# A change to a kernel

A Trainium2 kernel in Tile. Each change is traced through the code before it is run; then its result is given, and at the end why.

## The inputs

From the reference program:

~~~python
D_MODEL = 1024
BATCH = 1
SEQ = 256
DEPTH = 1
CHUNK = 64
Q_BLOCK = 128
HG_HEADS = 8
HG_DK = 128
HG_DV = D_MODEL // HG_HEADS
HG_KW = HG_HEADS * HG_DK
HG_VW = HG_HEADS * HG_DV
FOX_HEADS = 8
FOX_DH = 128
FOX_W = FOX_HEADS * FOX_DH
MEM_LEN = 256
MEM_HEADS = 4
MEM_DH = D_MODEL // MEM_HEADS
D_FF = 2816
N_BRANCH = 2
EPS = 1e-6
IN_SPLITS = [HG_KW, HG_KW, HG_VW, HG_VW, FOX_W, FOX_W, FOX_W, FOX_HEADS, N_BRANCH * D_MODEL]
IN_COLS = sum(IN_SPLITS)
IN_OFFSETS = list(np.cumsum(IN_SPLITS)[:-1])
kernel_name = "hgrn2_fox_macaron_sandwich_hybrid"
_drawn_inputs = setup_inputs
def setup_inputs(seed: int = 0) -> dict:
    key = jax.random.key(seed)
    ks = iter(jax.random.split(key, 40))
    f32 = jnp.float32
    def w(shape, fan_in):
        return jax.random.normal(next(ks), shape, f32) * (fan_in ** -0.5)
    def gain(shape):
        return 1.0 + 0.05 * jax.random.normal(next(ks), shape, f32)
    L, D = DEPTH, D_MODEL
    return {
        "x": jax.random.normal(next(ks), (BATCH, SEQ, D), f32),
        "mem": jax.random.normal(next(ks), (BATCH, MEM_LEN, D), f32),
        "ffn1_pre_g": gain((L, D)),
        "ffn1_w_in": w((L, D, 2 * D_FF), D),
        "ffn1_w_down": w((L, D_FF, D), D_FF),
        "ffn1_post_g": gain((L, D)),
        "mix_pre_g": gain((L, D)),
        "w_in": w((L, D, IN_COLS), D),
        "hg_lb_logits": 0.5 * jax.random.normal(next(ks), (L + 1, HG_HEADS, HG_DK), f32),
        "hg_norm_g": gain((L, HG_VW)),
        "fox_f_bias": 1.0 + 0.5 * jax.random.normal(next(ks), (L, FOX_HEADS), f32),
        "w_branch_a": w((L, HG_VW, D), HG_VW),
        "w_branch_b": w((L, FOX_W, D), FOX_W),
        "b_gate": 0.02 * jax.random.normal(next(ks), (L, N_BRANCH * D), f32),
        "w_out": w((L, D, D), D),
        "mix_post_g": gain((L, D)),
        "mem_pre_g": gain((L, D)),
        "mem_kv_g": gain((L, D)),
        "w_mq": w((L, D, D), D),
        "w_mkv": w((L, D, 2 * D), D),
        "w_mo": w((L, D, D), D),
        "mem_post_g": gain((L, D)),
        "ffn2_pre_g": gain((L, D)),
        "ffn2_w_in": w((L, D, 2 * D_FF), D),
        "ffn2_w_down": w((L, D_FF, D), D_FF),
        "ffn2_post_g": gain((L, D)),
    }
def setup_inputs(seed=0):
    import zlib
    import numpy as np
    out = dict(_drawn_inputs(seed))
    spreads = {}
    factors = {'b_gate': 8.0, 'ffn2_pre_g': 2.951, 'ffn2_post_g': 4.199}
    for name, (base, spread) in spreads.items():
        noise = np.random.default_rng([zlib.crc32(name.encode()), seed]).standard_normal(out[name].shape)
        drawn = base * np.exp(spread * noise) if base else spread * noise
        out[name] = __import__('jax').numpy.asarray(drawn.astype(out[name].dtype))
    for name, factor in factors.items():
        out[name] = (out[name] * factor).astype(out[name].dtype)
    return out
~~~

## The kernel

This version passes the check below. Parts that the changes do not touch are left out, as marked.

~~~python
import math
from contextlib import ExitStack, contextmanager
import concourse.bass as bass
import concourse.tile as tile
from concourse import mybir
from concourse.masks import make_identity
from concourse._compat import with_exitstack
F32 = mybir.dt.float32
F32R = mybir.dt.float32r
I32 = mybir.dt.int32
AF = mybir.ActivationFunctionType
ALU = mybir.AluOpType
AX = mybir.AxisListType
P = 128
D = 1024
T = 256
KB = D // P
D_FF = 2816
FC = 256
GF = 344
NFF = D_FF // FC
EPS = 1e-6
SC_RSTD = 0.375
BIG = 1e30
LEVELS = (0, 1, 2, 4, 8, 16, 32)
STAG = 3
L_ACT = 21
L_F1 = 24
L_IA = 36
L_WO = 28
L_MK = 108
L_MO = 21
L_F2 = 44
L_OA = 20
F_T = (8, 26)
F_O = (27, 42)
L_Y = 16
M_O = (24, 36)
R_AT = (18, 52, 86, 120, 160, 206, 252, 298, 344)
WARM = 8
X_AT = 11
QUADS_1 = (5, 8)
QUADS_2 = (3, 5, 7, 9)
PLAN = {("i_a", 0): 1, ("f_a", 0): 1, ("f_a", 1): 1, ("q_a", 0): 1, ("q_a", 1): 1, ("q_b", 0): 1, ("q_b", 1): 1, ("gates", 1): 1, ("gates", 2): 1, ("br_a", 0): 1, ("br_b", 0): 1, ("br_a", 1): 1, ("br_b", 1): 1, ("w_out", 0): 1, ("mk", 3): 1, ("mq", 1): 1}
_ORDER = [
    ("f1_in", 4 * NFF), ("f1_dn", 2 * NFF),
    ("q_a", 8), ("f_a", 8), ("i_a", 8), ("q_b", 8), ("k_b", 8), ("v_b", 8),
    ("gates", 16), ("br_a", 8), ("br_b", 8), ("w_out", 8),
    ("mk", 8), ("mv", 8), ("mq", 8), ("mo", 8),
    ("f2_in", 4 * NFF), ("f2_dn", 2 * NFF),
]
_AT = {}
_n = 0
for _name, _cnt in _ORDER:
    _AT[_name] = _n
    _n += _cnt
N_UNITS = _n
@with_exitstack
def block_kernel(ctx: ExitStack, tc: tile.TileContext, wts, head_in, gf_in, x_in, mem_in, memT_in, cols, rows, fbias, masks, out):
    nc = tc.nc
    V, S, G, PE = nc.vector, nc.scalar, nc.gpsimd, nc.tensor
    cp = ctx.enter_context(tc.tile_pool(name="consts", bufs=1))
    wp = ctx.enter_context(tc.tile_pool(name="weights", bufs=4))
    mp = ctx.enter_context(tc.tile_pool(name="data", bufs=21))
    sp = ctx.enter_context(tc.tile_pool(name="small", bufs=8))
    dp = ctx.enter_context(tc.tile_pool(name="dram", bufs=1, space=bass.MemoryType.DRAM))
    pp = ctx.enter_context(tc.tile_pool(name="psum", bufs=2, space=bass.MemoryType.PSUM))
    log = []
    def MM(*args, **kw):
        log.append(PE.matmul(*args, **kw).ins)
    @contextmanager
    def after(i):
        with tc.high_priority(), tc.issue_after(log[min(i, len(log) - 1)]):
            yield
    count = [0]
    def nm(s):
        count[0] += 1
        return f"{s}_{count[0]}"
    def m4(shape, dt=F32, n="m"):
        return mp.tile(shape, dt, tag="m4", name=nm(n))
    def s1(n=1, dt=F32, name="s"):
        return sp.tile([P, n], dt, tag=f"s{n}", name=nm(name), bufs=16)
    def acc():
        return pp.tile([P, 512], F32, tag="acc", name=nm("acc"), bufs=4)
    def mm():
        return pp.tile([P, 512], F32, tag="mm", name=nm("mm"), bufs=2)
    def trp():
        return pp.tile([P, 512], F32, tag="tr", name=nm("tr"), bufs=2)
    cache = {}
    loads = []
    def parts_of():
        return [wp.tile([P, D], F32R, tag=t, name=nm(t), bufs=8) for t in ("hi", "lo")]
    def load_split(src, n=512):
        raw = wp.tile([P, D], F32, tag="raw", name=nm("raw"), bufs=4)
        hi, lo = parts_of()
        r, h, l = raw, hi, lo
        if n < 512:
            r, h, l = (p.rearrange("p (k n) -> p k n", k=2)[:, :, :n] for p in (raw, hi, lo))
        loads.append(nc.sync.dma_start(r, src).ins)
        S.copy(h, r)
        V.tensor_tensor(out=l, in0=r, in1=h.bitcast(F32), op=ALU.subtract)
        return hi, lo
    def unit(name, i):
        u = _AT[name] + i
        if u not in cache:
            cache[u] = load_split(wts[u - 4])
        return cache[u]
    def chunk(name, c):
        return [unit(name, 4 * c + i) for i in range(4)]
    def blk(units, kb, n=512):
        hi, lo = units[kb // 2]
        o = (kb % 2) * 512
        return hi[:, o : o + n], lo[:, o : o + n]
    def split(hi, lo, src):
        S.copy(hi, src)
        V.tensor_tensor(out=lo, in0=src, in1=hi.bitcast(F32), op=ALU.subtract)
    class Pair:
        def __init__(self, n=2):
            self.h, self.l = [], []
            for _ in range(n):
                self.more()
        def more(self):
            self.h.append(m4([P, 4, T], F32R, "hT"))
            self.l.append(m4([P, 4, T], F32R, "lT"))
        def hi(self, kb, a=0, b=T):
            return self.h[kb // 4][:, kb % 4, a:b]
        def lo(self, kb, a=0, b=T):
            return self.l[kb // 4][:, kb % 4, a:b]
    def proj_tok(ps, X, units, h, n=512):
        a, b = h * P, h * P + P
        for kb in range(KB):
            wh, wl = blk(units, kb, n)
            MM(ps, X.hi(kb, a, b), wh, start=(kb == 0), stop=False)
            MM(ps, X.hi(kb, a, b), wl, start=False, stop=False)
            MM(ps, X.lo(kb, a, b), wh, start=False, stop=(kb == KB - 1))
    def proj_col(ps, X, units, cb):
        a, b = cb * P, cb * P + P
        for kb in range(KB):
            wh, wl = blk(units, kb)
            MM(ps, wh[:, a:b], X.hi(kb), start=(kb == 0), stop=False)
            MM(ps, wh[:, a:b], X.lo(kb), start=False, stop=False)
            MM(ps, wl[:, a:b], X.hi(kb), start=False, stop=(kb == KB - 1))
    def proj_col2(X, units, cbs):
        ps = mm()
        for j, cb in enumerate(cbs):
            proj_col(ps[:, j * T : (j + 1) * T], X, units, cb)
        return ps.rearrange("p (c t) -> p c t", c=2)
    def bc(a, shape, dim):
        return a.unsqueeze(dim).to_broadcast(shape)
    ones = cp.tile([P, P], F32, name="ones")
    V.memset(ones, 1.0)
    ident = cp.tile([P, P], F32, name="ident")
    make_identity(nc, ident)
    warm = s1(name="warm")
    xs = cp.tile([P, 2, D], F32, name="xs")
    cols_s = cp.tile([P, 64], F32, name="cols_s")
    fb_s = cp.tile([8, 1], F32, name="fb_s")
    masks_s = cp.tile([P, len(LEVELS), 64], I32, name="masks_s")
    junk = cp.tile([P, 512], F32, name="junk")
    G_F1, G_MIX, G_MEM, G_KV, G_F2, G_HG, C_LB = 0, 8, 16, 24, 32, 40, 48
    def rstd_of(s, scaled=True):
# ... lines 162 to 174 left out
        V.scalar_tensor_tensor(out=y, in0=w, scalar=80.0, in1=z, op0=ALU.add, op1=ALU.mult)
        if not scaled:
            return y
        r = s1(name="rstd")
        V.tensor_scalar(out=r, in0=y, scalar1=-SC_RSTD, scalar2=None, op0=ALU.mult)
        return r
    def ssq(dst, src):
        S.activation(junk[:, : src.shape[-1]], src, AF.Square, accum_out=dst)
    def rstd_x(src):
        s = s1(2, name="ss2")
        for j in range(2):
            ssq(s[:, j : j + 1], src[j])
        return rstd_of(s)
    def x_halves(h):
        return [xs[:, h, 0:512], xs[:, h, 512:]]
    def row_of(r2):
        ps = trp()
        for h in range(2):
            dg = sp.tile([P, P], F32, tag="diag", name=nm("diag"), bufs=2)
            V.tensor_scalar(out=dg, in0=ident, scalar1=r2[h], scalar2=None, op0=ALU.mult)
            MM(ps[:, h * P : (h + 1) * P], ones, dg, start=True, stop=True)
        row = sp.tile([P, T], F32, tag="row", name=nm("row"), bufs=2)
        S.copy(row, ps[:, :T])
        return row
    def gain_split(X, kb, src, g, a=0, b=T, first=False):
        gs = cols_s[:, g + kb : g + kb + 1] if isinstance(g, int) else g
        if first:
            V.tensor_scalar(out=X.hi(kb, a, b), in0=src, scalar1=gs, scalar2=None, op0=ALU.mult)
        else:
            S.activation(X.hi(kb, a, b), src, AF.Copy, scale=gs)
        V.scalar_tensor_tensor(out=X.lo(kb, a, b), in0=src, scalar=gs, in1=X.hi(kb, a, b).bitcast(F32), op0=ALU.mult, op1=ALU.subtract)
    def mixed(X, r):
# ... lines 207 to 211 left out
        N = Pair()
# ... lines 213 to 216 left out
        def form(o, x, y, op):
            for q in range(2):
                V.tensor_tensor(out=o[:, 2 * q : 2 * q + 2], in0=x(q), in1=y(q), op=op)
        def of(t):
            return lambda q: t[:, 2 * q : 2 * q + 2]
        def block(h, j):
            return lambda q: full[q][:, :, h * P : h * P + P].rearrange("p (k e) t -> p k e t", e=2)[:, :, j]
# ... lines 224 to 233 left out
    def to_T(X, src, h, g, qs=(0, 1)):
        for q in qs:
            ps = trp()
            for j in range(4):
                kb = 4 * q + j
                PE.transpose(ps[:, j * P : (j + 1) * P], src(kb), ident)
            for j in range(4):
                gain_split(X, 4 * q + j, ps[:, j * P : (j + 1) * P], g, h * P, h * P + P)
    def x_blocks(h):
        return lambda kb: xs[:, h, kb * P : (kb + 1) * P]
    def score_psum():
        return [p[:, a * T : (a + 1) * T] for p in (acc(), acc()) for a in range(2)]
    def load_row(i):
        r = m4([P, D], n="grow")
        nc.sync.dma_start(r, rows[i].partition_broadcast(P))
        return r
    def post(ps, h, grow, factor=1.0, store=False):
        s = s1(2, name="ss2")
        ts = []
        for j in range(2):
            ssq(s[:, j : j + 1], ps[j])
            t = sp.tile([P, 512], F32, tag="z2", name=nm("post"), bufs=3)
# ... lines 256 to 262 left out
    def post_last(ps, h, grow, factor):
        s = s1(2, name="ss2")
        ts = []
        for j in range(2):
# ... lines 267 to 275 left out
            t = sp.tile([P, 512], F32, tag="z2", name=nm("post"), bufs=3)
# ... lines 277 to 293 left out
    def ffn(w_in, w_dn, X, r2, n_tok, i_row, quads, sums, first_half, second_half=None):
# ... lines 295 to 297 left out
        def flush(n):
            if late:
                c = late.pop(0)
                tr = trp()
                trv = tr.rearrange("p (j t) -> p j t", j=2)
                with after(n):
                    for h in range(2):
                        for j in range(2):
                            PE.transpose(trv[:, j, h * P : (h + 1) * P], ats[c, h][:, j * P : (j + 1) * P], ident)
                    split(acts[c][:, 0], acts[c][:, 1], trv)
        mix = []
        def flush_half(c, h, n):
            trv = trp().rearrange("p (j t) -> p j t", j=2)[:, :, :P]
            hs = slice(h * P, h * P + P)
            with after(n):
                for j in range(2):
                    PE.transpose(trv[:, j], ats[c, h][:, j * P : (j + 1) * P], ident)
                split(acts[c][:, 0, :, hs], acts[c][:, 1, :, hs], trv)
        def act_evac(ps, c, h):
            sg = sp.tile([P, FC], F32, tag="c1", name=nm("sg"), bufs=7)
            if mix:
                silu = S.activation(sg, ps[:, :FC], AF.Silu)
            else:
                silu = S.activation(sg, ps[:, :FC], AF.Silu, scale=r2[h])
            if c == NFF - 1 and (c, 1 - h) in ats and not first_half:
                with tc.issue_after(silu.ins):
                    S.activation(warm, ones[:, 0:1], AF.Sqrt)
            a = sp.tile([P, FC], F32, tag="c1", name=nm("at"), bufs=7)
# ... lines 326 to 332 left out
        def quad(c, n_down):
# ... lines 334 to 336 left out
            def two(src):
                hi, lo = (p.rearrange("p (i n) -> p i n", i=2) for p in parts_of())
                split(hi, lo, src)
                return [(hi[:, i], lo[:, i]) for i in range(2)]
            B11, B21 = [], []
            if sums:
# ... lines 343 to 346 left out
                def sum_of(k):
                    W = wp.tile([P, 2, D], F32, tag="wide", name=nm("wide"), bufs=2)
                    for q in range(2):
                        loads.append(nc.sync.dma_start(W[:, q], sums[c][(0, 3, 2, 1)[k], q]).ins)
                    return two(W[:, 0].rearrange("p (i n) -> p i n", i=2)) + two(W[:, 1].rearrange("p (i n) -> p i n", i=2))
                def lower():
                    out = []
                    for q in range(2):
                        u = _AT[w_in] + 4 * c + 2 * q
                        raw = wp.tile([P, D], F32, tag="raw", name=nm("raw"), bufs=4).rearrange("p (i n) -> p i n", i=2)
                        loads.append(nc.sync.dma_start(raw, wts[u : u + 2, :, 512:].rearrange("i p n -> p i n")).ins)
                        out += two(raw)
                    return out
                summed = None
            else:
                wide, made = [], [[], [], []]
                for q in range(2):
                    W = wp.tile([P, 2, 2, 512], F32, tag="wide", name=nm("wide"), bufs=2)
                    raws = []
                    for i in range(2):
                        u = _AT[w_in] + 4 * c + 2 * q + i
                        raw = wp.tile([P, D], F32, tag="raw", name=nm("raw"), bufs=4)
# ... lines 369 to 384 left out
                def sum_of(k):
                    if k != 2:
                        t = made[min(k, 2)]
                        return two(t[0]) + two(t[1])
                    out = []
                    for W in wide:
                        V.tensor_tensor(out=W[:, :, 0], in0=W[:, :, 0], in1=W[:, :, 1], op=ALU.add)
                        out += two(W[:, :, 0])
                    return out
                def lower():
                    return two(wide[0][:, :, 1]) + two(wide[1][:, :, 1])
            T1 = sum_of(0)
            def X(h, j):
                hs = slice(h * P, h * P + P)
                return lambda i: (N.hi(2 * i + j)[:, hs], N.lo(2 * i + j)[:, hs])
            def F(h, l):
                return lambda i: (h[:, i], l[:, i])
            def prod(ps, A, B, i, start, stop=False):
                (ah, al), (bh, bl) = A(i), B[i]
                MM(ps, ah, bh, start=start and i == 0, stop=False, skip_group_check=True)
                MM(ps, ah, bl, start=False, stop=False, skip_group_check=True)
                MM(ps, al, bh, start=False, stop=i == 3, skip_group_check=True)
            def prods(ps, A, B, start, stop=False):
                for i in range(4):
                    prod(ps, A, B, i, start, stop)
            def keep(ps):
                t = sp.tile([P, 512], F32, tag="z2", name=nm("keep"), bufs=3)
                S.copy(t, ps)
                return t
            last = c == NFF - 2
            b1, b2, b3 = mm(), mm(), trp()
            n = len(log)
            for i in range(4):
                prod(b1, X(0, 0), B11, i, True)
                prod(b3, X(0, 1), B21, i, True, True)
            if len(late) == 2:
                flush(n + 4)
                flush(n + L_ACT)
            elif sums:
                flush(n + L_ACT)
            else:
                with tc.issue_after(summed):
                    flush(n + L_ACT)
            p1 = keep(b1)
# ... lines 429 to 433 left out
            w = keep(b1)
            n = len(log)
            down(n_down, 1)
            if last:
                flush_half(c, 0, n)
            T3 = sum_of(2)
# ... lines 440 to 442 left out
            act_evac(v, c + 1, 1)
            n = len(log)
            down(n_down + 1, 0)
            def fourth_product():
                prods(b1, X(1, 1), sum_of(3), False, True)
                act_evac(b1, c, 1)
            def third_product():
                prods(b2, F(s4h, s4l), lower(), False, True)
                V.tensor_tensor(out=w, in0=b2, in1=w, op=ALU.subtract)
                act_evac(w, c + 1, 0)
            down(n_down + 1, 1)
            if last:
                flush_half(c + 1, 1, n + L_ACT)
            if first_half:
                fourth_product()
                third_product()
            else:
                third_product()
                n = len(log)
                fourth_product()
            if last:
                flush_half(c + 1, 0, n + 12)
        def act_tok(c, h):
            ps = mm()
            proj_tok(ps, X, chunk(w_in, c), h)
            act_evac(ps, c, h)
        def act_first(c, bank):
            u = chunk(w_in, c)
            outs = [bank(), bank()]
            for kb in range(KB):
                wh, wl = blk(u, kb)
                for i in range(3):
                    for h in range(2):
                        a, b = h * P, h * P + P
                        x, w = ((X.hi(kb, a, b), wh), (X.lo(kb, a, b), wh), (X.hi(kb, a, b), wl))[i]
                        MM(outs[h], x, w, start=(kb == 0 and i == 0), stop=(kb == KB - 1 and i == 2))
            return outs
        def down(c, h, cols=((0, 512), (512, 1024))):
            act = acts[c]
            hs = slice(h * P, (h + 1) * P)
            for j in range(2):
                wh, wl = unit(w_dn, 2 * c + j)
                ah, al = act[:, 0, j, hs], act[:, 1, j, hs]
                for lo, up in cols:
                    for i, (a, w) in enumerate(((ah, wh), (ah, wl), (al, wh))):
                        MM(accs[h][lo // 512][:, lo % 512 : lo % 512 + up - lo], a, w[:, lo:up], start=(c == 0 and j == 0 and i == 0), stop=(c == (NFF - 2 if h and quads and quads[-1] == NFF - 2 else NFF - 1) and j == 1 and i == 2))
        for c in range(n_tok):
            acts[c] = m4([P, 2, 2, T], F32R, "act")
        for h in range(2):
            m = len(log)
            for c in range(n_tok):
                act_tok(c, h)
            if h == 0 and n_tok:
                second_half(m)
        accs = grow = None
# ... lines 498 to 506 left out
        for c in range(n_tok, NFF):
# ... lines 508 to 513 left out
            acts[c] = m4([P, 2, 2, T], F32R, "act")
            if c == 2 and first_half:
                n = len(log)
                outs = act_first(c, mm)
                for h in range(2):
                    flush(n + L_ACT + 24 * h)
                    act_evac(outs[h], c, h)
            else:
                for h in range(2):
                    n = len(log)
                    act_tok(c, h)
                    if c == 2 or c > NFF - STAG + 1 or c - 2 in quads:
                        flush(n + L_ACT)
            if c == NFF - 1:
                flush(n + L_ACT)
            if quads and c == max(2, quads[0] - 3):
                ready = mixed(X, r2)
            if quads and c == max(2, quads[0] - 2):
                mix.append(ready)
                X = ready[0]
            if grow is None and c >= quads[0] - 1:
                grow = load_row(i_row)
                if first_half:
                    with tc.issue_after(loads[-1]):
                        nc.sync.dma_start(masks_s, masks)
            if accs is None:
                accs = [[acc(), acc()], [acc(), acc()]]
            while done < min(c - 1, NFF - STAG):
                n = len(log)
                for h in range(2):
                    down(done, h)
                if c + 1 not in quads:
                    flush(n + L_ACT)
                done += 1
        left, right = (0, 512), (512, 1024)
        m = len(log)
        if done == NFF - 2:
            for k in (NFF - 2, NFF - 1):
                for cut in (left, right):
                    down(k, 0, (cut,))
            flush_half(NFF - 2, 1, m + L_Y)
        else:
            for cut in (left, right):
                for c in range(done, NFF):
                    down(c, 0, (cut,))
            flush(m + L_ACT)
        post(accs[0], 0, grow, 0.5, not first_half)
        m = len(log)
        ends = (NFF - 1, NFF - 2) if done == NFF - 2 else range(done, NFF)
        if first_half:
            for c in ends:
                down(c, 1)
            first_half(m)
            post(accs[1], 1, grow, 0.5)
        else:
            for cut in (left, right):
                for c in ends:
                    down(c, 1, (cut,))
            post_last(accs[1], 1, grow, 0.5)
    X1 = Pair()
    heads = [wp.tile([P, D], F32, tag="raw", name=nm("head"), bufs=4) for kb in range(4)]
    for _ in range(2):
        wide = wp.tile([P, 2, D], F32, tag="wide", name=nm("head"), bufs=2)
        heads += [wide[:, 0], wide[:, 1]]
    for kb in range(KB):
        loads.append(nc.sync.dma_start(heads[kb][:, : T + 512 + KB], head_in[kb]).ins)
    warm_last = S.activation(warm, ones[:, 0:1], AF.Silu).ins
    wps = trp()
    for _ in range(WARM):
        MM(wps[:, :P], ones, ones, start=True, stop=True)
    lo_last = warm_last
    for kb in range(KB):
        if kb % 2 == 0:
            cache[_AT["f1_in"] + kb // 2] = parts_of()
        hi, lo = (p[:, kb % 2 * 512 : kb % 2 * 512 + 512] for p in cache[_AT["f1_in"] + kb // 2])
        w = heads[kb][:, T : T + 512]
        with tc.issue_after(lo_last):
            S.copy(hi, w)
        gain_split(X1, kb, heads[kb][:, :T], heads[kb][:, T + 512 + kb : T + 512 + kb + 1], first=kb == 0)
        lo_last = V.tensor_tensor(out=lo, in0=w, in1=hi.bitcast(F32), op=ALU.subtract).ins
    def norm_1():
        with tc.issue_after(loads[X_AT]):
            for h in range(2):
                nc.sync.dma_start(xs[:, h], x_in[:, h])
        with tc.issue_after(loads[-1]):
            nc.sync.dma_start(cols_s, cols)
            nc.sync.dma_start(fb_s, fbias)
        return [rstd_x(x_halves(h)) for h in range(2)]
    X2 = Pair(0)
    r2 = [None, None]
    def half(X, r, h, g, *ms):
        for i, m in enumerate(ms):
            with after(m):
                to_T(X, x_blocks(h), h, g, (i,) if len(ms) == 2 else (0, 1))
        r[h] = rstd_x(x_halves(h))
    def first(m):
        X2.more()
        X2.more()
        half(X2, r2, 0, G_MIX, m + L_F1)
    ffn("f1_in", "f1_dn", X1, norm_1, 0, 0, QUADS_1, None, first)
    sums = {c: dp.tile([4, 2, P, D], F32, name=f"sums_{c}") for c in QUADS_2}
    steps = [(c, q, i) for c in QUADS_2 for q in range(2) for i in range(2)]
    slots = []
    def load_step():
        if len(slots) < len(steps):
            c, q, i = steps[len(slots)]
            W = wp.tile([P, 2, 2, 512], F32, tag="wide", name=nm("wide"), bufs=2)
            for e in range(2):
                G.dma_start(W[:, e].rearrange("p j n -> p (j n)"), wts[_AT["f2_in"] + 4 * (c + e - 1) + 2 * q + i])
            slots.append(W)
    n_made = [0]
    def make_sums(n=1):
        for _ in range(n):
            if n_made[0] == len(steps):
                return
            c, q, i = steps[n_made[0]]
            W = slots[n_made[0]]
            n_made[0] += 1
            for out_, a_, b_ in ((W[:, 0, 0], W[:, 0, 0], W[:, 1, 0]), (W[:, 1, 0], W[:, 1, 0], W[:, 1, 1]), (W[:, 1, 1], W[:, 0, 0], W[:, 1, 1]), (W[:, 0, 1], W[:, 1, 1], W[:, 0, 1])):
                V.tensor_tensor(out=out_, in0=a_, in1=b_, op=ALU.add)
            for e in range(2):
                G.dma_start(sums[c][2 * e : 2 * e + 2, q, :, i * 512 : i * 512 + 512].rearrange("k p n -> p k n"), W[:, e])
            load_step()
    def at(name, c=0):
        make_sums(PLAN.get((name, c), 0))
    for _ in range(2):
        load_step()
    iv = [m4([P, 2, 512], n="iv") for _ in range(2)]
    for h in range(2):
        m = len(log)
        for c in range(2):
            ps = mm()
            proj_tok(ps, X2, chunk("i_a", c), h)
            iv_last = S.activation(iv[c][:, h, :], ps, AF.Copy, scale=r2[h]).ins
        if h == 0:
            half(X2, r2, 1, G_MIX, m + L_IA)
        at("i_a", h)
    row2 = row_of(r2)
    lbv = cp.tile([P, 8], F32, name="lbv")
    olb = cp.tile([P, 8], F32, name="olb")
    l2 = cols_s[:, C_LB : C_LB + 16].rearrange("p (i h) -> p i h", i=2)
    lmx = s1(8, name="lmx")
    V.tensor_tensor(out=lmx, in0=l2[:, 0], in1=l2[:, 1], op=ALU.max)
    le = s1(16, name="le")
    V.tensor_tensor(out=le.rearrange("p (i h) -> p i h", i=2), in0=l2, in1=bc(lmx, [P, 2, 8], 1), op=ALU.subtract)
    with tc.issue_after(iv_last):
        S.activation(le, le, AF.Exp)
    lsum = s1(8, name="lsum")
    V.tensor_tensor(out=lsum, in0=le[:, 0:8], in1=le[:, 8:16], op=ALU.add)
    V.reciprocal(lsum, lsum)
    V.tensor_tensor(out=lbv, in0=le[:, 0:8], in1=lsum, op=ALU.mult)
    V.tensor_scalar(out=olb, in0=lbv, scalar1=-1.0, scalar2=1.0, op0=ALU.mult, op1=ALU.add)
    fT, kT_, qT_ = [], [], []
    for c in range(2):
        u = chunk("f_a", c)
        f, k = m4([P, 4, T], n="f"), m4([P, 4, T], n="k")
        for j in range(2):
            js = slice(2 * j, 2 * j + 2)
            ps = proj_col2(X2, u, (2 * j, 2 * j + 1))
            f_last = V.tensor_tensor(out=f[:, js], in0=ps, in1=bc(row2, [P, 2, T], 1), op=ALU.mult).ins
            S.activation(f[:, js], f[:, js], AF.Sigmoid)
            for i in (2 * j, 2 * j + 1):
                hd = 4 * c + i
                V.tensor_scalar(out=f[:, i], in0=f[:, i], scalar1=olb[:, hd : hd + 1], scalar2=lbv[:, hd : hd + 1], op0=ALU.mult, op1=ALU.add)
        V.tensor_scalar(out=k, in0=f, scalar1=-1.0, scalar2=1.0, op0=ALU.mult, op1=ALU.add)
        fT.append(f)
        kT_.append(k)
        at("f_a", c)
    for c in range(2):
        u = chunk("q_a", c)
        q = m4([P, 4, T], n="q")
        for j in range(2):
            js = slice(2 * j, 2 * j + 2)
            ps = proj_col2(X2, u, (2 * j, 2 * j + 1))
            z = sp.tile([P, 2, T], F32, tag="z2", name=nm("z2"), bufs=3)
            V.tensor_tensor(out=z, in0=ps, in1=bc(row2, [P, 2, T], 1), op=ALU.mult)
            S.activation(q[:, js], z, AF.Sigmoid)
            V.tensor_tensor(out=q[:, js], in0=q[:, js], in1=z, op=ALU.mult)
        qT_.append(q)
        at("q_a", c)
    masks32 = cp.tile([P, len(LEVELS) - 1, 32], I32, name="masks32")
    with tc.issue_after(f_last):
        V.tensor_tensor(out=masks32, in0=masks_s[:, : len(LEVELS) - 1, 0:32], in1=masks_s[:, : len(LEVELS) - 1, 32:64], op=ALU.bitwise_or)
    def odd(a, m):
        return a.rearrange("p (n i m) -> p n i m", i=2, m=m)[:, :, 1] if m else a
    def odd_even(g, m):
        Qv = qT_[g].rearrange("p h t -> p (h t)").rearrange("p (a i m) -> p a i m", i=2, m=m)[:, :, 1]
        Kv = kT_[g].rearrange("p h t -> p (h t)").rearrange("p (a i m) -> p a i m", i=2, m=m)[:, :, 0]
        return Qv, Kv
    class Rec:
        def __init__(self, g):
            self.g, self.f = g, fT[g]
            self.aux = m4([P, D], n="aux")
            self.ATd = self.aux[:, 256:512]
            self.T = [self.aux[:, 512:], sp.tile([P, T], F32, tag="tq", name=nm("tq"), bufs=2)]
            G.memset(self.ATd, 0.0)
            self.AT = self.f.rearrange("p h t -> p (h t)").rearrange("p (h b t) -> p h b t", h=4, b=2)
            self.cur = self.f.rearrange("p h t -> p (h t)")
            self.li = 0
        def products(self, m):
            K, Q = kT_[self.g], qT_[self.g]
            self.ps = acc()
            if m < 32:
                w = 16 if m else 32
                for i in range(4):
                    for b in range(2):
                        for k in range(4):
                            t0, o = 128 * b + 32 * k, (i * 2 + b) * w
                            MM(self.ps[32 * k : 32 * k + 32, o : o + w], K[:, i, t0 : t0 + 32], odd(Q[:, i, t0 : t0 + 32], m), start=True, stop=True, tile_position=(0, 32 * k))
            elif m == 32:
                for i in range(4):
                    for b in range(2):
                        for c in range(2):
                            t0, o = 128 * b + 64 * c, (i * 2 + b) * 32
                            MM(self.ps[64 * c : 64 * c + 32, o : o + 32], K[:, i, t0 : t0 + 32], Q[:, i, t0 + 32 : t0 + 64], start=True, stop=True, tile_position=(0, 64 * c))
            elif m == 64:
                for i in range(4):
                    for b in range(2):
                        t0 = 128 * b
                        MM(self.ps[64 * b : 64 * b + 64, i * 64 : i * 64 + 64], K[:, i, t0 : t0 + 64], Q[:, i, t0 + 64 : t0 + 128], start=True, stop=True)
            else:
                for i in range(4):
                    MM(self.ps[:, i * P : (i + 1) * P], K[:, i, 0:128], Q[:, i, 128:256], start=True, stop=True)
        def grow(self, m):
            K, Q = kT_[self.g], qT_[self.g]
# ... lines 739 to 772 left out
    recs = [Rec(0), Rec(1)]
    r0 = len(log)
    Gt = [m4([P, D], n="G") for _ in range(2)]
    zf = [s1(8, name="zf") for _ in range(2)]
    for c in range(3):
        u = [load_split(gf_in[4 * c + i], GF) for i in range(4)]
        n = min(GF, D - c * GF)
        for h in range(2):
            ps = mm()
            proj_tok(ps[:, :GF], X2, u, h, GF)
            sg = sp.tile([P, 512], F32, tag="z2", name=nm("z2"), bufs=3)[:, :n]
# ... lines 784 to 787 left out
    fz = sp.tile([8, T], F32, tag="fz", name="fz", bufs=1)
    fa = sp.tile([8, T], F32, tag="fa", name="fa", bufs=1)
    cc = sp.tile([8, T], F32, tag="fz", name="cc", bufs=1)
    cd = dp.tile([8, T], F32, name="cd")
    def forget(m):
        pf = trp()
        with after(m):
            for h in range(2):
                PE.transpose(pf[0:8, h * P : (h + 1) * P], zf[h], ident)
        V.tensor_scalar(out=fz, in0=pf[0:8, :T], scalar1=fb_s, scalar2=None, op0=ALU.add)
        V.scalar_tensor_tensor(out=fa, in0=fz, scalar=-1.0, in1=fz, op0=ALU.mult, op1=ALU.max)
        with tc.issue_after(sig_last):
            S.activation(fa, fa, AF.Exp, scale=-1.0)
        S.activation(fa, fa, AF.Ln, bias=1.0)
# ... lines 802 to 805 left out
    for c in range(2):
        for name, lst, sc in (("k_b", kb_, 1.0), ("q_b", qb_, 1.0 / math.sqrt(128.0))):
            u = chunk(name, c)
            t = m4([P, 4, T], n=name)
            m = len(log)
            for j in range(2):
                ps = proj_col2(X2, u, (2 * j, 2 * j + 1))
# ... lines 813 to 815 left out
            at(name, c)
            if c == 0 and name == "k_b":
                forget(m + 30)
    for li, m in enumerate(LEVELS + (64, 128)):
        with after(r0 + R_AT[li]):
            for r in recs:
                r.products(m)
# ... lines 823 to 826 left out
                r.keep(m, li)
    ATs, A128s = [r.AT for r in recs], [r.A128 for r in recs]
    OA = Pair()
    for h in range(2):
        ps = [acc(), acc()]
        for hd in range(8):
            g, i = hd // 4, hd % 4
            isl = slice(i * P, (i + 1) * P)
            o = ps[g][:, isl]
            MM(o, ATs[g][:, i, h, :], iv[g][:, h, isl], start=True, stop=(h == 0))
            if h == 1:
                MM(o, A128s[g][:, i, :], iv[g][:, 0, isl], start=False, stop=True)
        r = rstd_x(ps)
        for j in range(2):
            V.scalar_tensor_tensor(out=Gt[h][:, j * 512 : (j + 1) * 512], in0=ps[j], scalar=r, in1=Gt[h][:, j * 512 : (j + 1) * 512], op0=ALU.mult, op1=ALU.mult)
    cbc = m4([P, 8, P], n="cbc")
    G.dma_start(cbc, cd[:, 0:P].partition_broadcast(P))
    cbm = []
    for g in range(2):
        t = m4([P, 4, T], n="cbm")
        G.dma_start(t, cd[4 * g : 4 * g + 4, :].partition_broadcast(P))
        tv = t.rearrange("p h (b s) -> p (h b) s", b=2)
        G.affine_select(out=tv, in_=tv, pattern=[[0, 8], [-1, P]], compare_op=ALU.is_ge, fill=BIG, base=0, channel_multiplier=1)
        cbm.append(t)
    ct = s1(16, name="ct")
    pc = trp()
    for h in range(2):
        PE.transpose(pc[:, h * 8 : h * 8 + 8], cc[:, h * P : (h + 1) * P], ident[0:8, 0:8])
    V.tensor_copy(ct, pc[:, :16])
    ps_, pT0s, pT1s = {}, [], []
    def fox_scores(g):
        k, q = kb_[g], qb_[g]
        for h in range(2):
            ns = P * (h + 1)
            if h == 0:
                pv = trp().rearrange("p (i s) -> p i s", i=4)
                pv = [pv[:, i] for i in range(4)]
                p = sp.tile([P, 4, P], F32, tag="z2", name=nm("p0"), bufs=3)
            else:
                pv = score_psum()
                p = m4([P, 4, T], n="p1")
            mx, sm = s1(4, name="mx"), s1(4, name="sm")
            for i in range(4):
                MM(pv[i], q[:, i, h * P : (h + 1) * P], k[:, i, :ns], start=True, stop=True)
            for i in range(4):
                hd = 4 * g + i
                c1 = ct[:, h * 8 + hd : h * 8 + hd + 1]
                if h == 1:
                    V.scalar_tensor_tensor(out=p[:, i, 0:P], in0=pv[i][:, 0:P], scalar=c1, in1=cbc[:, hd], op0=ALU.add, op1=ALU.subtract)
                ds_ = slice(h * P, (h + 1) * P)
                V.scalar_tensor_tensor(out=p[:, i, ds_], in0=pv[i][:, ds_], scalar=c1, in1=cbm[g][:, i, ds_], op0=ALU.add, op1=ALU.subtract)
            V.tensor_reduce(out=mx, in_=p, axis=AX.X, op=ALU.max, negate=True)
            for i in range(4):
                S.activation(p[:, i], p[:, i], AF.Exp, bias=mx[:, i : i + 1], accum_out=sm[:, i : i + 1])
            V.reciprocal(sm, sm)
            V.tensor_tensor(out=p, in0=p, in1=bc(sm, [P, 4, ns], 2), op=ALU.mult)
            ps_[g, h] = p
    def fox_pT(g):
        pT0 = m4([P, 4, T], n="pT0")
        pT1 = sp.tile([P, 4, P], F32, tag="pT1", name=nm("pT1"), bufs=1)
        for h in range(2):
            for b in range(h + 1):
                tr = trp()
                for i in range(4):
                    PE.transpose(tr[:, i * P : (i + 1) * P], ps_[g, h][:, i, b * P : (b + 1) * P], ident)
                trv = tr.rearrange("p (i s) -> p i s", i=4)
                if b == 0:
                    S.copy(pT0[:, :, h * P : (h + 1) * P], trv)
                else:
                    V.tensor_copy(pT1, trv)
        pT0s.append(pT0)
        pT1s.append(pT1)
    OB = Pair(0)
    def fox_out(g):
        v, pT0, pT1 = vb_[g], pT0s[g], pT1s[g]
        OB.more()
        for j in range(2):
            po = acc()
            for a in range(2):
                i = 2 * j + a
                isl = slice(i * P, (i + 1) * P)
                MM(po[:, a * T : (a + 1) * T], v[:, 0, isl], pT0[:, i], start=True, stop=False)
                MM(po[:, a * T + P : (a + 1) * T], v[:, 1, isl], pT1[:, i], start=False, stop=True)
            i2 = slice(2 * j, 2 * j + 2)
            split(OB.h[g][:, i2], OB.l[g][:, i2], po.rearrange("p (a t) -> p a t", a=2))
    fox_scores(0)
    fox_scores(1)
    for c in range(2):
        u = chunk("v_b", c)
        t = m4([P, 2, 512], n="v_b")
        for h in range(2):
            ps = mm()
            proj_tok(ps, X2, u, h)
            S.activation(t[:, h, :], ps, AF.Copy, scale=r2[h])
        vb_.append(t)
        at("v_b", c)
    for h in range(2):
        with after(len(log) - L_OA * (2 - h)):
            to_T(OA, lambda kb: Gt[h][:, kb * P : (kb + 1) * P], h, G_HG)
    zs = []
    brows = []
    def gates(c):
        u = chunk("gates", c)
        z = m4([P, 2, 512], n="zg")
        if c == 0:
            brows.append(wp.tile([P, 4, 512], F32, tag="wide", name=nm("brow"), bufs=2))
        brow = brows[0][:, c]
        with tc.issue_after(loads[-1]):
            nc.sync.dma_start(brow, rows[4 + c // 2, c % 2 * 512 : c % 2 * 512 + 512].partition_broadcast(P))
        for h in range(2):
            ps = mm()
            proj_tok(ps, X2, u, h)
            V.scalar_tensor_tensor(out=z[:, h], in0=ps, scalar=r2[h], in1=brow, op0=ALU.mult, op1=ALU.add)
        zs.append(z)
        at("gates", c)
    m = len(log)
    gates(0)
    for g in range(2):
        with after(m + F_T[g]):
            fox_pT(g)
        with after(m + F_O[g]):
            fox_out(g)
    memT_s = [m4([P, 4, T], n="memT") for _ in range(2)]
    for j in range(2):
        nc.sync.dma_start(memT_s[j], memT_in[:, 4 * j : 4 * j + 4, :])
    M = Pair()
    for kb in range(KB):
        gain_split(M, kb, memT_s[kb // 4][:, kb % 4, :], G_KV)
    rm = []
    for h in range(2):
        ms = m4([P, D], n="ms")
        nc.sync.dma_start(ms, mem_in[:, h])
        rm.append(rstd_x([ms[:, 0:512], ms[:, 512:]]))
    for c in range(1, 4):
        gates(c)
    for c in (0, 2, 1, 3):
        S.activation(zs[c], zs[c], AF.Sigmoid)
    g2 = load_row(1)
    Y = Pair()
    def y_T(c, h, m):
        tr = trp()
        with after(m):
            for i in range(4):
                PE.transpose(tr[:, i * P : (i + 1) * P], zs[c][:, h, i * P : (i + 1) * P], ident)
            hs = slice(h * P, (h + 1) * P)
            split(Y.h[c][:, :, hs], Y.l[c][:, :, hs], tr.rearrange("p (i t) -> p i t", i=4))
    for c in range(2):
        for name, X, zc in (("br_a", OA, c), ("br_b", OB, 2 + c)):
            u = chunk(name, c)
            for h in range(2):
                z = zs[zc][:, h]
                m = len(log)
                ps = mm()
                proj_tok(ps, X, u, h)
                if zc != c and h == 1:
                    y_T(c, 0, m + L_Y)
                if zc == c and h == 0 and c:
                    y_T(c - 1, 1, m + L_Y)
                V.tensor_tensor(out=z, in0=ps, in1=z, op=ALU.mult)
                if zc != c:
                    za = zs[c][:, h]
                    V.tensor_tensor(out=za, in0=za, in1=z, op=ALU.add)
            at(name, c)
    def rows_proj(ps, X, name, h, kbs, cols=(0, 1)):
        a, b = h * P, h * P + P
        for kb in kbs:
            wh, wl = unit(name, kb)
            for n in cols:
                ns = slice(n * 512, (n + 1) * 512)
                for i, (xx, w) in enumerate(((X.hi(kb, a, b), wh), (X.hi(kb, a, b), wl), (X.lo(kb, a, b), wh))):
                    MM(ps[n], xx, w[:, ns], start=(kb == 0 and i == 0), stop=(kb == KB - 1 and i == 2))
    X3 = Pair()
    r3 = [None, None]
    po = [[acc(), acc()], [acc(), acc()]]
    m = len(log)
    for h in range(2):
        rows_proj(po[h], Y, "w_out", h, range(0, 4))
        if h == 0:
            y_T(1, 1, m + L_Y)
    at("w_out", 0)
    rowm = row_of(rm)
    rows_proj(po[0], Y, "w_out", 0, range(4, 8))
    post(po[0], 0, g2)
    m = len(log)
    rows_proj(po[1], Y, "w_out", 1, range(4, 8))
    post(po[1], 1, g2)
    KM, QM, VM = Pair(0), Pair(0), Pair(0)
    m = len(log)
    for c in range(2):
        u = chunk("mk", c)
        KM.more()
        for j in range(2):
            js = slice(2 * j, 2 * j + 2)
            ps = proj_col2(M, u, (2 * j, 2 * j + 1))
            t = sp.tile([P, 2, T], F32, tag="z2", name=nm("km"), bufs=3)
            V.tensor_tensor(out=t, in0=ps, in1=bc(rowm, [P, 2, T], 1), op=ALU.mult)
            split(KM.h[c][:, js], KM.l[c][:, js], t)
            at("mk", 2 * c + j)
            if j == 0:
                half(X3, r3, c, G_MEM, m + (L_WO, L_MK)[c], m + (L_WO, L_MK)[c] + 16)
    for c in range(2):
        u = chunk("mq", c)
        QM.more()
        for j in range(2):
            js = slice(2 * j, 2 * j + 2)
            ps = proj_col2(X3, u, (2 * j, 2 * j + 1))
            split(QM.h[c][:, js], QM.l[c][:, js], ps)
        at("mq", c)
    def mem_v(c):
        u = chunk("mv", c)
        VM.more()
        for h in range(2):
            ps = mm()
            proj_tok(ps, M, u, h)
            vh = VM.h[c].rearrange("p a t -> p (a t)")[:, h * 512 : (h + 1) * 512]
            vl = VM.l[c].rearrange("p a t -> p (a t)")[:, h * 512 : (h + 1) * 512]
            S.activation(vh, ps, AF.Copy, scale=rm[h])
            V.scalar_tensor_tensor(out=vl, in0=ps, scalar=rm[h], in1=vh.bitcast(F32), op0=ALU.mult, op1=ALU.subtract)
    mem_v(0)
    pT = Pair()
    for h in range(2):
        a, b = h * P, (h + 1) * P
        sc = s1(name="sc")
        V.tensor_scalar(out=sc, in0=r3[h], scalar1=1.0 / 16.0, scalar2=None, op0=ALU.mult)
        pv = score_psum()
        for i in range(4):
            for j in range(2):
                kb = 2 * i + j
                MM(pv[i], QM.hi(kb, a, b), KM.hi(kb), start=(j == 0), stop=False)
                MM(pv[i], QM.hi(kb, a, b), KM.lo(kb), start=False, stop=False)
                MM(pv[i], QM.lo(kb, a, b), KM.hi(kb), start=False, stop=(j == 1))
        mx, sm = s1(4, name="mx"), s1(4, name="sm")
        for i in range(4):
            V.tensor_reduce(out=mx[:, i : i + 1], in_=pv[i], axis=AX.X, op=ALU.max, negate=True)
        V.tensor_scalar(out=mx, in0=mx, scalar1=sc, scalar2=None, op0=ALU.mult)
        p = m4([P, 4, T], n="pm")
        for i in range(4):
            S.activation(p[:, i], pv[i], AF.Exp, bias=mx[:, i : i + 1], scale=sc, accum_out=sm[:, i : i + 1])
# ... lines 1065 to 1072 left out
    AO = Pair()
# ... lines 1074 to 1086 left out
    at("mv", 0)
    m = len(log)
    mem_v(1)
    at("mv", 1)
    for i in range(2):
        with after(m + M_O[i]):
            mem_out(i)
    for i in range(2, 4):
# ... lines 1095 to 1103 left out
    post(po[0], 0, g3)
    m = len(log)
    rows_proj(po[1], AO, "mo", 1, range(3, KB))
    half(X4, r4, 0, G_F2, m + L_MO)
    post(po[1], 1, g3)
    def second(m):
        half(X4, r4, 1, G_F2, m + L_F2)
    ffn("f2_in", "f2_dn", X4, r4, 2, 3, QUADS_2, sums, None, second)
def _layout(inputs):
# ... lines 1113 to 1115 left out
    def by_cols(w):
        n = w.shape[1] // 512
        return w.reshape(4, 2, P, n, 512).transpose(3, 0, 2, 1, 4).reshape(n * 4, P, D)
    def ff_cols(w):
        w = w.reshape(4, 2, P, 2, NFF, FC).transpose(4, 0, 2, 1, 3, 5)
        return w.reshape(NFF * 4, P, D)
    def by_rows(w):
        return w.reshape(-1, P, D)
    wi = a["w_in"][0]
    names = ("q_a", "f_a", "i_a", "g_a", "q_b", "k_b", "v_b")
    parts = {n: by_cols(wi[:, i * D : (i + 1) * D]) for i, n in enumerate(names)}
    gf = np.concatenate([wi[:, 3 * D : 4 * D], wi[:, 7 * D : 7 * D + 8]], axis=1)
    gf = gf.reshape(4, 2, P, 3, GF).transpose(3, 0, 2, 1, 4).reshape(12, P, 2, GF)
    parts["gates"] = by_cols(wi[:, 7 * D + 8 :])
    parts["br_a"] = by_cols(a["w_branch_a"][0])
    parts["br_b"] = by_cols(a["w_branch_b"][0])
    parts["w_out"] = by_rows(a["w_out"][0])
    parts["mk"] = by_cols(a["w_mkv"][0][:, :D])
    parts["mv"] = by_cols(a["w_mkv"][0][:, D:])
    parts["mq"] = by_cols(a["w_mq"][0])
    parts["mo"] = by_rows(a["w_mo"][0])
    for f in ("1", "2"):
# ... lines 1138 to 1140 left out
    def nat(x):
        return x[0].reshape(2, P, D).transpose(1, 0, 2)
    def tra(x):
        return x[0].T.reshape(KB, P, T).transpose(1, 0, 2)
    def col(v):
        return v.reshape(-1, P).T
# ... lines 1147 to 1167 left out
def kernel(**inputs):
# ... lines 1169 to 1172 left out
    for name, a in _layout(inputs).items():
        arrays[f"in_{name}_dram"] = a
        args.append(nc.dram_tensor(f"in_{name}_dram", a.shape, mybir.dt.from_np(a.dtype), kind="ExternalInput").ap())
    args.append(nc.dram_tensor("out_0_dram", (T, D), F32, kind="ExternalOutput").ap())
    with tile.TileContext(nc) as tc:
        block_kernel(tc, *args)
    r = _run(nc, [arrays], core_ids=[0])
    return r.results[0]["out_0_dram"].reshape(1, T, D)
~~~

## The check

Each version is built for the chip and then run in the instruction-level simulator with its race detector on. The run must end, and the outputs must be finite and agree with the reference within bounds. A version can fail by a data race, a semaphore race, a deadlock, NaN or inf, wrong values, a read of memory that it has not written, or a refusal by the build. The simulator fills memory that was never written with NaN and refuses most reads of bytes that still belong to an earlier tile. Tile gives a tile its slot at its first write; tiles of one tag take their slots in the order in which the code first writes them, while other ready work may be reordered; a deadlock over slots is found when the kernel is built. The race detector takes semaphore waits and drains, with what follows from them, as order. Queue order serves between TensorE's matmuls and transposes, except in the row-tile case below; on another engine it does not order a compute instruction's write after an earlier compute instruction's read, whatever the distance. It also counts as data races, when nothing orders them, two engines on one PSUM bank and 32-partition quadrant, reads included; two matmuls from different row tiles of one tiling mode into one bank and quadrant; and two Pool instructions in which different Q7 cores both read or both write the same 16 partitions, the cores being counted from each operand's start partition. A wait on an engine's compute instruction covers its earlier compute instructions. Most reads of SBUF or PSUM bytes last written under another tensor's name are refused, padding included.

## Change 1, to the kernel above

~~~diff
--- before.py
+++ after.py
@@ -635,7 +635,10 @@
                 G.dma_start(sums[c][2 * e : 2 * e + 2, q, :, i * 512 : i * 512 + 512].rearrange("k p n -> p k n"), W[:, e])
             load_step()
     def at(name, c=0):
-        make_sums(PLAN.get((name, c), 0))
+        if PLAN.get((name, c), 0):
+            last = next(i for i in reversed(nc.cur_bb.bb.instructions) if i.engine == mybir.EngineType.DVE)
+            with tc.issue_after(last):
+                make_sums(PLAN[name, c])
     for _ in range(2):
         load_step()
     iv = [m4([P, 2, 512], n="iv") for _ in range(2)]
~~~

### Trace

1. The single hunk is in `at`. For each `PLAN` entry it finds the DVE instruction traced last and runs `make_sums` under `tc.issue_after(last)`. It adds no buffer, bank or shape. The code inside touches tag `wide` (bufs=2), the `sums` DRAM tiles, four DVE adds per step, and Pool-issued DMAs. The value is now read as `PLAN[name, c]`, the same count as before (1 wherever present). The local `last` shadows nothing used inside `at`.

2. Meaning of the new edge. `issue_after(ins)` adds a NoSync edge from each instruction the block traces on the engine of `ins`. Here that engine is DVE, so the four `V.tensor_tensor` adds of a step must be issued after `last`. The `G.dma_start` stores and loads get no edge directly. The stores read what the adds write, so they follow the adds. Previously the adds could be scheduled ahead of DVE work still waiting for something.

3. First trip: `at("i_a", 0)`. Two `load_step()` calls fill both `wide` slots with steps 0 and 1. The last DVE instruction belongs to `half(X2, r2, 1, ...)`, which was traced just before, and its last DVE work is `rstd_x`. Does that work need step 0's slot? It reads `xs` and small tiles only, so no cycle. Step 0 is then added and stored, its slot comes free, and `load_step` brings step 2.

4. Middle trips: `f_a` 0 and 1, `q_a` 0 and 1, `q_b` 0 and 1. The last DVE instruction in the `f_a` case is the `k` computation, and in the `q_a` case the `q` product. Neither reads a `wide` tile. For `q_b` the DVE lines are partly left out, but nothing printed there allocates from `wide`. These trips raise the counts: seven plan entries are spent before `gates`, so steps 0 to 6 are made and `len(slots)` is 2 + 7 = 9. Steps 7 and 8 are the outstanding holders of the two slots.

5. Is there another user of tag `wide` in this span? Yes: `brows.append(wp.tile([P, 4, 512], F32, tag="wide", ..., bufs=2))` in `gates(0)`. Its first write is the `nc.sync.dma_start(brow, ...)` of `gates(0)`. In code order that follows the first writes of steps 0 to 8 and precedes that of step 9. Therefore `brow` can take a slot only when step 7 or step 8 is released.

6. When is step 7 released? `PLAN` has no `v_b` entry and no `("gates", 0)` entry. The next call that makes sums is `at("gates", 1)`. Step 7's tile is released after its adds and its two stores. Step 8's tile waits for `at("gates", 2)`.

7. What is `last` at `at("gates", 1)`? The lines before it in `gates(1)` are `proj_tok(ps, X2, u, h)` and `V.scalar_tensor_tensor(out=z[:, h], in0=ps, scalar=r2[h], in1=brow, ...)` for h = 0 and 1, then `zs.append(z)`. The last DVE instruction is the h = 1 `scalar_tensor_tensor`, which reads `brows[0][:, 1]`.

8. Following the chain: step 7's adds must come after that `scalar_tensor_tensor`. It needs the DMA into `brow[:, 1]`, and the tile needs a slot. The slot needs the release of step 7 or step 8. Step 7's release needs step 7's adds, which closes the cycle. Step 8 offers no way out: its adds are held behind the last DVE instruction of `gates(2)`, which also reads `brow`.

9. Did the earlier version escape this by a printed line? Its adds for step 7 read only `W`, already loaded, so DVE could take them while the gate's `scalar_tensor_tensor` stood blocked. The freed slot then went to `brow`. The new edge removes precisely that freedom.

10. Remaining places. `br_a`, `br_b`, `w_out`, `mk` and `mq` come after the last use of `brow`; the DVE operations just before their sums take no new `wide` tile. Operand legality is unchanged, since the adds are still fp32 in SBUF. The edge only adds order, so it opens no race.

11. Weighing: the cycle of step 8 does not depend on timing. Two slots, both held by steps whose adds wait for a reader of the third tile, leave no schedule. The slot search should stall while the kernel is built, so a deadlock is forecast, met before any run.

Verdict before the run: it deadlocks (chance of passing: 4 in 100).

### Result

The version deadlocked.

~~~text
DeadlockException: Deadlock detected!
Tile brow_759_4313 (needed by I-4314, InstDMACopy from kernel.py::938) is waiting for a slot of tag 'wide' of pool 'weights' (bufs=2); all of that tag's slots are held by wide_613_3103, wide_644_3366.
Tile tr_766_4381 (needed by I-4382, InstMatmult from kernel.py::894) is waiting for a slot of tag 'tr' of pool 'psum' (bufs=2); all of that tag's slots are held by tr_764_4369, tr_765_4375.
Tile mm_819_4531 (needed by I-4532, InstMatmult from kernel.py::70) is waiting for a slot of tag 'mm' of pool 'psum' (bufs=2); all of that tag's slots are held by mm_760_4315, mm_761_4341.
Tile hi_839_4680 (needed by I-4683, InstTensorCopy from kernel.py::100) is waiting for a slot of tag 'hi' of pool 'weights' (bufs=8); all of that tag's slots are held by hi_807_4506, hi_810_4512, hi_813_4518, hi_816_4524, hi_823_4593, hi_826_4599, hi_829_4605, hi_832_4611.
Tile raw_858_4767 (needed by I-4770, InstDMACopy from kernel.py::99) is waiting for a slot of tag 'raw' of pool 'weights' (bufs=4); all of that tag's slots are held by raw_838_4679, raw_841_4685, raw_844_4691, raw_847_4697.
If the tiles on a line above must be live at the same time, raise bufs= for their tag or give some of them another tag.
  line 1180, in kernel: with tile.TileContext(nc) as tc:
~~~

## Trying a fix

Steps 5 to 8 of the trace found it: brow_759 of gates(0) waits for a 'wide' slot, and wide_613 and wide_644 are steps 7 and 8, whose adds wait for readers of brow. The repair must anchor both `gates` sums before those readers, and this one still traces step 9's load after brow's first write.

~~~diff
--- before.py
+++ after.py
@@ -937,4 +937,5 @@
         with tc.issue_after(loads[-1]):
             nc.sync.dma_start(brow, rows[4 + c // 2, c % 2 * 512 : c % 2 * 512 + 512].partition_broadcast(P))
+        at("gates", c)
         for h in range(2):
             ps = mm()
@@ -942,5 +943,4 @@
             V.scalar_tensor_tensor(out=z[:, h], in0=ps, scalar=r2[h], in1=brow, op0=ALU.mult, op1=ALU.add)
         zs.append(z)
-        at("gates", c)
     m = len(log)
     gates(0)
~~~

In gates(1) and gates(2) the last DVE instruction is now the subtract of the chunk's fourth `load_split`, which needs no `brow`. Step 7 can be stored and its slot goes to `brow`, whose first write is still traced before step 9's load; step 9 then follows step 8. No space is added. The risk is a changed order in the left-out parts, or a second slot cycle hidden so far; the later sums use no waiting 'wide' tile. Chance of passing: 89 in 100.

The patched version passed the check.

The run confirms that a schedule exists and the check passes; the patched version was not run on a chip. The patch cures the cycle and keeps the edge. It gives up holding the `gates` sums behind the gates' own `scalar_tensor_tensor`. "The repair must anchor both `gates` sums" is too strong: once step 7's slot goes to `brow`, step 8's adds may wait for a reader in `gates(2)`. No run tested moving only step 7's anchor.

## Why change 1 failed

A slot is free only after every use of its tile, and tiles of one tag are first written in code order, as the check's text says. So when every slot of a tag is held, the work that frees at least one of them must not wait for a reader of the next tile of that tag. Here the adds of both held steps waited for such readers. In the kernel before the change, the same two slots stood full before `brow`, but nothing tied the adds to its readers, so they could go earlier.

On a chip. The build stops while the instructions are being ordered, so no program exists and nothing reaches a chip.

The trace in hindsight. The forecast was right, and steps 5 to 8 decided it. Step 4 touches the left-out lines of the `q_b` loop, which it says; step 3 leans on `rstd_of`, whose printed tail ends in a DVE operation. The failing run settles that the list search picks an instruction late enough to close the cycle, and that no release of step 7 or 8 comes before `brow`. The patched version shows that the edge itself can stay when the instruction that the search picks does not need `brow`.

To carry over. When an ordering edge is added to work that frees a pool slot, check whether its new predecessor reads, or waits for work that reads, a tile of the same tag whose first write still waits for a slot. If so, at least one slot must be freed for that tile by work that does not wait for its readers.
